# A change to a kernel

A Trainium2 kernel in raw Bass. Each change is traced through the code before it is run; then its result is given, and at the end why.

## The inputs

From the reference program:

~~~python
D_MODEL = 1024
BATCH = 1
SEQ = 256
DEPTH = 2
CHUNK = 64
N_MEM = 256
NORM_EPS = 1e-6
NEG_BIG = -1e30
GATE_CLIP = 60.0
MIX_WIDTH = D_MODEL
POOL_WIDTH = MIX_WIDTH // 2
POOL_WINDOWS = (2, 4, 8, 16)
POOL_GROUPS = len(POOL_WINDOWS)
POOL_GROUP_DIM = POOL_WIDTH // POOL_GROUPS
REC_WIDTH = MIX_WIDTH - POOL_WIDTH
REC_EXPAND = 128
REC_HEADS = REC_WIDTH // REC_EXPAND
REC_HEAD_DIM = REC_WIDTH // REC_HEADS
ATT_HEADS = 16
ATT_HEAD_DIM = MIX_WIDTH // ATT_HEADS
BAND_CHUNKS = 8
BAND = (BAND_CHUNKS + 1) * CHUNK
REL_CLIP = 256
MEM_HEADS = 4
MEM_HEAD_DIM = D_MODEL // MEM_HEADS
FF_DIM = 4 * D_MODEL
N_EVEN = (DEPTH + 1) // 2
N_ODD = DEPTH // 2
N_A_LAYERS = DEPTH // 2
N_B_LAYERS = DEPTH - N_A_LAYERS
HEAD_DIM = 64
SB_HEADS = D_MODEL // HEAD_DIM
SWA_Q_HEADS = D_MODEL // HEAD_DIM
SWA_KV_HEADS = 4
SWA_GROUP = SWA_Q_HEADS // SWA_KV_HEADS
WINDOW = 128
Q_BLOCK = 128
D_FF = 2816
ROPE_THETA = 10000.0
RMS_EPS = 1e-6
FFN_RES_SCALE = 0.5
def setup_inputs(seed=0):
    out = dict(first_inputs(seed))
    for name, value in second_inputs(seed + 1).items():
        if name != "x":
            out[name + "_2"] = value
    return out
def setup_inputs(seed=0):
    import zlib
    import numpy as np
    out = dict(_drawn_inputs(seed))
    spreads = {}
    factors = {'rec_out_gain': 2.774,
     'rel_bias': 4.163,
     'ffn1_norm_2': 8.0,
     'mix_norm_2': 8.0,
     'ffn2_norm_2': 8.0,
     'kv_norm_2': 8.0,
     'swa_sinks_2': 200.0,
     'final_norm_2': 23.749}
    for name, (base, spread) in spreads.items():
        noise = np.random.default_rng([zlib.crc32(name.encode()), seed]).standard_normal(out[name].shape)
        drawn = base * np.exp(spread * noise) if base else spread * noise
        out[name] = __import__('jax').numpy.asarray(drawn.astype(out[name].dtype))
    for name, factor in factors.items():
        out[name] = (out[name] * factor).astype(out[name].dtype)
    return out
~~~

## The kernel

This version passes the check below. Parts that the changes do not touch are left out, as marked.

~~~python
from contextlib import ExitStack
import numpy as np
import concourse.bass as bass
from concourse import mybir
P = 128
S = 256
TB = S // P
D = 1024
KT = D // P
CH = 256
RAW = 3
RING = 3
AHEAD = RING - 1
# ... lines 14 to 16 left out
REL = 256
FF = 4096
DFF = 2816
LEVELS = (64, 32, 16, 8, 4, 2, 1)
# ... lines 21 to 27 stand in the diff
TURNS_BEHIND = {4: 0, 5: 1, 6: 2, 7: 3, 8: 4, 9: 5, 11: 6, 12: 7}
CONTEXTS_BEHIND = {5: (0,), 6: (1,), 8: (2,), 9: (3,), 11: (4,), 12: (5,), 13: (6, 7)}
class Counts:
    def __init__(self, norm, rms, xn, turned, x, y, chunk, copied, hid, hid_hi, up, head, ctx, rot, front):
        self.norm, self.rms, self.xn, self.turned, self.x, self.y = norm, rms, xn, turned, x, y
        self.chunk, self.copied = chunk, copied
        self.hid, self.hid_hi, self.up, self.head, self.ctx, self.rot, self.front = hid, hid_hi, up, head, ctx, rot, front
def constants():
# ... lines 36 to 41 left out
    for m in LEVELS:
# ... lines 43 to 48 left out
        same = (i[:, None] // (2 * m)) == (i[None, :] // (2 * m))
# ... lines 50 to 87 left out
def build(nc, a, out):
# ... lines 89 to 100 left out
    with ctx:
# ... lines 102 to 106 left out
        at_h = sb("at_h", [P, KT, S], f32r)
        at_l = sb("at_l", [P, KT, S], f32r)
# ... lines 109 to 120 left out
        Y = ctx.enter_context(nc.psum_tensor("Y", [P, 4, 512], f32))
        C = ctx.enter_context(nc.psum_tensor("C", [P, 4, 512], f32))
# ... lines 123 to 128 left out
        def tiles(ap, n):
            return ap.rearrange("p (a b) -> p a b", a=n)
# ... lines 131 to 134 left out
        both = [tiles(room(4 * S), 4) for _ in range(2)]
# ... lines 136 to 147 left out
        flat = "p a b -> p (a b)"
# ... lines 149 to 184 left out
        chunk_done = sem("chunk_done")
        cols_copied = sem("cols_copied")
        up_used = sem("up_used")
        y_ready = sem("y_ready")
        squared = sem("squared")
        guessed = sem("guessed")
        x_ready = sem("x_ready")
        xn_ready = sem("xn_ready")
        xt_ready = sem("xt_ready")
        at_hi = sem("at_hi")
# ... lines 195 to 233 left out
        turned, rotated = sem("turned"), sem("rotated")
# ... lines 235 to 256 left out
        stick_cols = by_parts("sb_w_qkv_2")
        kv_cols = [("kv_w_2", None, 1, "N", "at"), ("kv_w_2", None, 0, "T", "at")]
# ... lines 259 to 272 left out
        kv_to = [wide(vt, 0), halves(kT, 0)]
# ... lines 274 to 280 left out
        net = [("norm", "at"), ("even_cols", even_cols, even_to), ("even",), ("rows", "w_out_ab", 0),
               ("meanwhile", mem_k(0) + mem_v(0), mem_k_to + v_to)]
        for l in range(2):
            if l == 1:
                net += [("meanwhile", mem_k(1)[2:], mem_k_to[2:]), ("att", "band", qkv_cols, "w_o_att"),
                        ("meanwhile", mem_v(1), v_to)]
            net += [("cols", mem_q(l), q_to), ("softmax", 4), ("rows", "w_mem_o", l)]
            net += [("meanwhile", mem_k(1)[:2], mem_k_to[:2])] if l == 0 else [("post",), ("norm", "at")]
            net += [("relu_ff", l)]
        net += [("post",), ("norm", "ahead")]
# ... lines 291 to 303 stand in the diff
            if s[0] == "norm":
                return dict(norm=1, rms=s[1] != "same", xn=2, turned=4 * (s[1] != "out"))
            if s[0] == "post":
                return dict(norm=1, rms=1, x=2)
            if s[0] == "meanwhile":
                return dict(norm=2, rms=2, x=2, xn=2, turned=4, chunk=len(s[1]), copied=len(s[1]))
            if s[0] == "add":
                return dict(x=2)
            if s[0] == "cols":
                return dict(chunk=len(s[1]), copied=len(s[1]))
            if s[0] == "even_cols":
                return dict(norm=1, rms=1, xn=2, turned=4, chunk=len(s[1]), copied=len(s[1]))
            if s[0] == "rows":
# ... lines 317 to 332 left out
        before, so_far = [], dict(norm=0, rms=0, xn=0, turned=0, x=0, y=0, chunk=0, copied=0, hid=0,
# ... lines 334 to 341 left out
        for s, at in before:
# ... lines 343 to 371 left out
        def _(sp):
# ... lines 373 to 380 left out
            for s, at in before:
# ... lines 382 to 395 left out
                elif s[0] == "relu_ff":
                    l, end = s[1], n + 2 * N_REL - 1
                    load(col("w_ff1", l, 0), n % RAW, n)
                    with nc.sync.Fori(0, (N_REL - 1) // 3) as t:
                        for j in range(3):
                            up, down = n + 1 + 2 * j, n + 2 + 2 * j
# ... lines 402 to 404 left out
                elif s[0] == "swiglu":
                    wi, wo, l, end = s[1] + "_w_in_2", s[1] + "_w_out_2", s[2], n + 3 * N_GLU - 1
# ... lines 407 to 415 left out
                elif s == ("norm", "out"):
                    for b in range(TB):
                        sp.wait_ge(xn_ready, at.xn + b + 1)
# ... lines 419 to 421 left out
        def _(pool):
# ... lines 423 to 433 left out
            for s, at in before:
# ... lines 435 to 439 left out
                if s[0] == "even_cols":
                    pool.dma_start(lb, a["rec_lb_logits"][0].partition_broadcast(P)).then_inc(lb_in, 16)
                    pool.wait_ge(chunk_done, at.chunk + 2)
                    for i in range(2):
                        pool.dma_start(pool_c[i], a["pool"][:, i * 4 * S:(i + 1) * 4 * S]).then_inc(pool_in, 16)
                    pool.wait_ge(chunk_done, at.chunk + 4)
                    for to, src in ((og, a["rec_out_gain"][0].partition_broadcast(P)),
# ... lines 447 to 449 left out
                        pool.dma_start(to, src).then_inc(even_in, 16)
                elif s[0] == "kv_cols":
                    pool.wait_ge(x_ready, at.x)
                    for to, src in ((rope[:, 0, :], a["cos"]), (rope[:, 1, :], a["sin"]), (turn_c, a["turn"]),
                                    (low_c, a["low"]), (high_c, a["high"]), (mask, a["swa"]),
                                    (sinks[:, 0:16], a["swa_sinks_2"][0].partition_broadcast(P))):
                        pool.dma_start(to, src).then_inc(swa_in, 16)
# ... lines 457 to 459 left out
                elif s[0] == "att" and s[1] == "band":
                    pool.wait_ge(x_ready, at.x)
# ... lines 462 to 464 left out
                    def load_bias(p):
# ... lines 466 to 469 left out
                        for q, keys in ((0, S), (64, 192)):
                            src = bass.AP(table.tensor, first + q, [[1, 64], [2 * REL + 1, 2], [1, keys]])
                            pool.dma_start(to[q:q + 64, :, 0:keys], src).then_inc(bias_in[p % 2], 16)
# ... lines 473 to 478 left out
                elif s[0] == "att":
                    pool.wait_ge(x_ready, at.x)
                    for to, src in ((mask[:, 0:P], a["strict"]), (suffix_c, a["suffix"]), (minus_c, a["minus"])):
                        pool.dma_start(to, src).then_inc(stick_in, 16)
                    pool.wait_ge(stick_in, 48)
                    nc.gpsimd.tensor_scalar(unseen_b[:], mask[:, 0:P], -1.0, -NEG, ALU.add, ALU.mult).then_inc(unseen_ready, 1)
# ... lines 485 to 491 left out
        def _(act):
            seq = [0]
            def again(ins):
                seq[0] += 1
                ins.then_inc(act_seq, 1)
                act.wait_ge(act_seq, seq[0])
            def exp_and_ln():
                nc.scalar.preload_act_table_set("natural_log_exp_and_others")
            def hi(n, t=None):
                if n >= N_CHUNKS:
                    return
                step = (lambda k, v: v) if t is None else (lambda k, v: t * k + v)
                act.wait_ge(loaded[n % RAW], step(6 // RAW * 16, 16 * (n // RAW + 1)))
# ... lines 505 to 514 stand in the diff
                nc.scalar.activation(stat[:, 2, j:j + 1], stat[:, 1, j:j + 1], ACT.Exp, scale=-0.5).then_inc(guessed, 1)
            def norm_guess(to, at, behind_rows=False):
                for b in range(TB):
                    if behind_rows and b == 1:
                        hi(at.chunk - 1 + AHEAD)
# ... lines 520 to 523 left out
                    else:
                        act.wait_ge(x_ready, at.x - 1 + b)
                    guess(mem_x[:, b, :] if to == "mem" else x[:, b, :], b, at)
            def norm_hi(to, at, banks, blocks=range(TB)):
                for b in blocks:
                    for h in range(2):
# ... lines 530 to 542 stand in the diff
                    act.wait_ge(kdup_ready, 1)
                    nc.scalar.activation(kdup, C[:, 2:4, :].rearrange("p a (b c) -> p (a b) c", b=2), ACT.Copy) \
                        .then_inc(kdup_copied, 1)
                if to == "out":
                    return
                if at.chunk == 0:
                    hi(0)
                norm_hi(to, at, C)
                if at.chunk == 0:
                    for n in range(1, AHEAD):
# ... lines 553 to 565 stand in the diff
                nc.scalar.activation(to[i], tiles(C[:, i % 4, :], 2), f).then_inc(cols_copied, 1)
            def part_copied(i, kind, at):
                act.wait_ge(chunk_done, at.chunk + i + 1)
                to, src, size = qkv_to[i], tiles(part_bank(i), 2), 64 ** -0.5 if PARTS[i][0] == "q" else 1.0
                if kind == "band" and PARTS[i][0] == "q":
                    to, src = backwards(to.rearrange(flat)), tiles(part_bank(i), 4)
                nc.scalar.activation(to, src, ACT.Copy, scale=size).then_inc(cols_copied, 1)
            def meanwhile(specs, to, at, behind_rows):
                then = behind_post(at)
                post(at, behind_rows)
                n = len(specs)
                for i in range(n):
                    hi(at.chunk + i + AHEAD)
                    if n > 2 and i == n - 1:
                        norm_hi("at", then, Y)
                    copied(i, specs, to, at)
                    if i == 0:
                        norm_guess("at", then)
                if n == 2:
                    norm_hi("at", then, Y)
            def cols(specs, to, at):
                for i in range(len(specs)):
                    hi(at.chunk + i + AHEAD)
                    copied(i, specs, to, at)
            def kv_cols_(to, at):
                for i in range(2):
                    hi(at.chunk + i + AHEAD)
                    if i == 1:
                        norm_hi("mem", at, C)
                    act.wait_ge(chunk_done, at.chunk + i + 1)
                    nc.scalar.activation(to[i], tiles(Y[:, 2 + i, :], 2), ACT.Copy).then_inc(cols_copied, 1)
            def rows(at, first):
                for i in range(first, 3):
                    hi(at.chunk + i + AHEAD)
            def front_out(at):
                act.wait_ge(front_turned, at.front + 1)
                return nc.scalar.activation(hid_h[:, 0, :], C[:, 0, :], ACT.Copy)
            def relu_ff(at, same):
                n = at.chunk
                def units(j, t=None):
                    step = (lambda v: v) if t is None else (lambda v: t * 3 + v)
                    act.wait_ge(chunk_done, n + 2 * j if t is None else t * 6 + (n + 2 * j))
                    nc.scalar.activation(relu[j % 3], C[:, j % 3, :], ACT.Relu).then_inc(cols_copied, 1)
                    act.wait_ge(cols_copied, step(at.copied + j + 1))
                    nc.scalar.activation(full[j % 3], relu[j % 3], ACT.Square)
                    nc.scalar.activation(hid_h[:, j % 3, :], relu[j % 3], ACT.Square).then_inc(hid_hi, 1)
                hi(n + AHEAD)
                act.wait_ge(chunk_done, n + 1)
                nc.scalar.activation(relu[0], front_bank(same), ACT.Relu).then_inc(cols_copied, 1)
                act.wait_ge(cols_copied, at.copied + 1)
                nc.scalar.activation(full[0], relu[0], ACT.Square).then_inc(front_ready, 1)
                hi(n + 1 + AHEAD)
                front_out(at).then_inc(hid_hi, 1)
                units(1)
                hi(n + 2 + AHEAD)
                def two(j, t=None):
                    hi(n + 1 + 2 * j + AHEAD, t)
                    units(j + 1, t)
                    hi(n + 2 + 2 * j + AHEAD, t)
                with nc.scalar.Fori(0, REL_TURNS) as t:
                    for j in range(1, 4):
# ... lines 627 to 633 stand in the diff
                    step = (lambda k, v: v) if t is None else (lambda k, v: t * k + v)
                    act.wait_ge(chunk_done, step(6, n + 3 * j))
                    nc.scalar.activation(relu[j % 2], C[:, 2 * (j % 2), :], ACT.Silu).then_inc(cols_copied, 1)
                hi(n + AHEAD)
                act.wait_ge(chunk_done, n + 1)
                nc.scalar.activation(relu[0], Y[:, 0, :], ACT.Silu).then_inc(cols_copied, 1)
                hi(n + 1 + AHEAD)
                def three(j, t=None):
                    b = n + 2 + 3 * j + AHEAD
                    hi(b, t)
# ... lines 644 to 646 left out
                    hi(b + 1, t)
                    hi(b + 2, t)
                three(0)
                with nc.scalar.Fori(0, GLU_TURNS) as t:
                    for j in range(1, 3):
# ... lines 652 to 658 stand in the diff
                else:
                    act.wait_ge(probs_used, at.head + (i + 1 if kind == "mem" else 2 * i + 2))
                if kind == "mem":
                    nc.scalar.activation(at_h[:, 2 * i:2 * i + 2, :], tiles(ctx_bank(kind, i), 2), ACT.Copy).then_inc(ctx_hi, 1)
                elif kind == "band":
                    nc.scalar.activation(tiles(att_pair(0, i), 2), backwards(att_bank(i)), ACT.Copy).then_inc(ctx_hi, 1)
                elif kind == "stick":
                    nc.scalar.activation(att_pair(0, i), att_bank(i), ACT.Copy).then_inc(ctx_hi, 1)
                else:
                    nc.scalar.activation(at_h[:, i, :], ctx_bank(kind, i), ACT.Copy).then_inc(ctx_hi, 1)
            def softmax(heads, at):
                h0 = at.head
                for i in range(heads + 4):
# ... lines 672 to 680 left out
                    if 2 <= i < heads + 2:
# ... lines 682 to 685 left out
                        nc.scalar.activation(pT[k % 2], C[:, 2 + k % 2, :], ACT.Copy).then_inc(probs_copied, 1)
# ... lines 687 to 721 left out
            def att(kind, at):
# ... lines 723 to 767 left out
            def even(at):
# ... lines 769 to 784 left out
                again(nc.scalar.activation(h_stat[:, 1, :], h_stat[:, 0, :], ACT.Ln, bias=eps[:, 0:1], scale=1.0 / P))
                nc.scalar.activation(h_stat[:, 2, :], h_stat[:, 1, :], ACT.Exp, scale=-0.5).then_inc(rec_guessed, 1)
                hi(at.chunk + AHEAD)
                for b in range(TB):
                    act.wait_ge(rec_turned, b + 1)
                    nc.scalar.activation(at_h[:, 4:8, b * P:(b + 1) * P], tiles(C[:, b, :], 4), ACT.Copy).then_inc(rec_hi, 1)
                hi(at.chunk + 1 + AHEAD)
# ... lines 792 to 802 stand in the diff
                    post(at, behind)
                elif s[0] in ("cols", "q_cols"):
                    cols(s[1], s[2], at)
                elif s[0] == "kv_cols":
# ... lines 807 to 809 left out
                elif s[0] == "rows":
                    rows(at, 2 if s[1] == "w_out_ab" else 0)
                elif s[0] == "relu_ff":
                    relu_ff(at, net[i - 1][0] == "meanwhile")
                elif s[0] == "swiglu":
                    swiglu(at)
# ... lines 816 to 827 left out
        def _(dve):
            V = nc.vector
            seq = [0]
            def again(ins):
                seq[0] += 1
                ins.then_inc(dve_seq, 1)
                dve.wait_ge(dve_seq, seq[0])
            def lo(n, t=None):
                if n >= N_CHUNKS:
                    return
                dve.wait_ge(hi_split, n + 1 if t is None else t * 6 + (n + 1))
                V.tensor_tensor(w_lo[:, n % RING, :], raw[:, n % RAW, :], w_hi[:, n % RING, :].bitcast(f32),
                                ALU.subtract).then_inc(lo_split, 1)
            def newton(guess, mean, scratch):
                again(V.tensor_tensor(scratch[0], guess, guess, ALU.mult))
# ... lines 843 to 869 stand in the diff
                    for k in range(2):
                        dve.wait_ge(at_hi, at.turned + 2 * b + k + 1)
                        part = (slice(None), slice(4 * k, 4 * k + 4), slice(b * P, (b + 1) * P))
                        V.tensor_tensor(l[part], tiles(banks[:, 2 * b + k, :], 4), h[part].bitcast(f32),
                                        ALU.subtract).then_inc(at_lo, 1)
            def norm(to, at):
                norm_scale(to, at)
                if to == "out":
                    return
                if at.chunk == 0:
                    lo(0)
                norm_lo(to, at, C, [0])
                if at.chunk > 0:
                    lo(at.chunk - 1 + AHEAD)
                norm_lo(to, at, C, [1])
# ... lines 885 to 892 stand in the diff
                for b in range(TB):
                    if behind_lo and b == 1:
                        lo(at.chunk - 1 + AHEAD)
# ... lines 896 to 920 stand in the diff
                post(at, True)
                for i in range(n):
                    lo(at.chunk + i + AHEAD)
                    if i == 0:
                        norm_scale("at", then)
                    if i == n - 1:
                        norm_lo("at", then, Y)
            def add(factor, at, blocks=range(TB)):
                for b in blocks:
                    if b == 0:
                        dve.wait_ge(y_ready, at.y)
                    else:
                        dve.wait_ge(chunk_done, at.chunk)
                    V.scalar_tensor_tensor(x[:, b, :], Y[:, 2 * b:2 * b + 2, :].rearrange(flat), factor, x[:, b, :],
                                           ALU.mult, ALU.add).then_inc(x_ready, 1)
# ... lines 936 to 941 left out
            def relu_ff(at):
                n = at.chunk
                def units(j, t=None):
                    dve.wait_ge(hid_hi, at.hid_hi + j + 1 if t is None else t * 3 + (at.hid_hi + j + 1))
# ... lines 946 to 961 left out
            def swiglu(at):
                n = at.chunk
                def units(j, t=None):
                    step = (lambda k, v: v) if t is None else (lambda k, v: t * k + v)
                    dve.wait_ge(chunk_done, step(6, n + 3 * j + 1))
                    dve.wait_ge(cols_copied, step(2, at.copied + j + 1))
# ... lines 968 to 975 left out
                dve.wait_ge(chunk_done, n + 2)
                dve.wait_ge(cols_copied, at.copied + 1)
# ... lines 978 to 992 left out
            def contexts(i, at, kind):
                dve.wait_ge(ctx_hi, at.ctx + i + 1)
                if kind == "mem":
                    V.tensor_tensor(at_l[:, 2 * i:2 * i + 2, :], tiles(ctx_bank(kind, i), 2),
                                    at_h[:, 2 * i:2 * i + 2, :].bitcast(f32), ALU.subtract).then_inc(ctx_lo, 1)
# ... lines 998 to 1027 left out
            def maxima(kind, p, at, bank):
# ... lines 1029 to 1047 left out
                if kind == "swa":
# ... lines 1049 to 1051 left out
                    V.tensor_tensor(tiles(a_stat[:, 3, four], 2), m, sink[0], ALU.add).then_inc(scores_max, 2)
# ... lines 1053 to 1081 left out
            def keeps(p):
                for h in (2 * p, 2 * p + 1):
# ... lines 1084 to 1086 left out
                    V.scalar_tensor_tensor(pair_pr[p % 3][:, h % 2, :], stick_bank(h)[:, 0:SEEN], 0.0, band_sc[h % 4],
                                           ALU.max, ALU.add).then_inc(keep_ready, 1)
            def att(kind, at):
# ... lines 1090 to 1108 left out
            def rope_(t, c, done, bank=None):
                turned_to = Y[:, c if bank is None else bank, :]
                cos, sin = (rope[:, i:i + 1, :].broadcast_to([P, 2, S]) for i in range(2))
                dve.wait_ge(turned, done + c + 1)
# ... lines 1113 to 1116 left out
                V.tensor_tensor(halves(t, c), tiles(rot[0], 2), tiles(rot[1], 2), ALU.add).then_inc(rotated, 1)
# ... lines 1118 to 1133 left out
            def even_cols_(n, at):
                f = f_t.rearrange(flat)
                by_block = lambda t: t[:, None, :].broadcast_to([P, TB, 512])
                for i in range(n):
# ... lines 1138 to 1146 left out
                    elif i == 3:
                        dve.wait_ge(cols_copied, at.copied + 4)
# ... lines 1149 to 1167 left out
                    elif i == 8:
                        dve.wait_ge(gates_ln, 1)
                        dve.wait_ge(keys_shared, 1)
                        V.tensor_tensor(f, soft_f, xn[:, 0, :], ALU.add).then_inc(decays_ready, 1)
            def even(at):
# ... lines 1173 to 1210 left out
                for b in range(TB):
                    r = h_stat[:, 6, 4 * b:4 * b + 4][:, :, None].broadcast_to([P, 4, P])
                    again(V.tensor_tensor(tiles(xn[:, b, 0:512], 4), tiles(C[:, 2 + b, :], 4), r, ALU.mult))
                    V.tensor_tensor(xn[:, b, 0:512], xn[:, b, 0:512], g_t[:, b, :], ALU.mult).then_inc(rec_normed, 1)
                lo(at.chunk + AHEAD)
                for b in range(TB):
                    dve.wait_ge(rec_hi, b + 1)
                    part = (slice(None), slice(4, 8), slice(b * P, (b + 1) * P))
                    V.tensor_tensor(at_l[part], tiles(C[:, b, :], 4), at_h[part].bitcast(f32), ALU.subtract).then_inc(rec_lo, 1)
                lo(at.chunk + 1 + AHEAD)
            for i, (s, at) in enumerate(before):
                if s == ("norm", "same"):
                    rope_keys(at)
                elif s == ("norm", "ahead"):
                    (last, last_at) = before[i - 1]
# ... lines 1226 to 1232 stand in the diff
                    norm(s[1], at)
                elif s[0] == "post":
                    post(at)
                elif s[0] == "add":
                    add(s[1], at)
# ... lines 1238 to 1241 left out
                elif s[0] == "kv_cols":
# ... lines 1243 to 1257 left out
                elif s[0] == "att":
                    att(s[1], at)
                elif s[0] == "even":
                    even(at)
        @block.tensor
        def _(pe):
# ... lines 1264 to 1270 stand in the diff
                    if j == 1:
                        split_ready(n)
                    elif j == 0:
                        pe.wait_ge(hi_split, n + 1)
                    for k in range(KT):
                        if j != 1 and k % 4 == 0:
# ... lines 1277 to 1288 stand in the diff
                for b in range(TB):
                    for k in range(2):
                        last = nc.tensor.transpose(C[:, 0, k * S + b * P:k * S + (b + 1) * P],
                                                   full[0][:, b * S + k * P:b * S + (k + 1) * P], ident[:])
                last.then_inc(front_turned, 1)
            def col_chunk(n, kind, h, l, bank, t=None, split=None, some=range(2)):
                split_ready(n, t)
                if split is not None:
                    pe.wait_ge(at_lo, split + 1)
                wh, wl = (w[:, n % RING, :].rearrange("p (k c) -> p k c", k=KT) for w in (w_hi, w_lo))
                for i in some:
                    part = slice(i * P, (i + 1) * P)
                    to = bank[:, i * S:(i + 1) * S]
                    if kind == "T":
                        passes = [((wh[:, k, part], h[:, k, :]), (wh[:, k, part], l[:, k, :]), (wl[:, k, part], h[:, k, :]))
                                  for k in range(KT)]
                    else:
                        passes = [((h[:, k, part], wh[:, k, :]), (h[:, k, part], wl[:, k, :]), (l[:, k, part], wh[:, k, :]))
# ... lines 1307 to 1310 left out
                    for step, (k, j) in enumerate(order):
                        if split is not None and step % 4 == 0 and (kind == "N" or i == 0) and step // KT != 1:
                            pe.wait_ge(at_hi if step < KT else at_lo, split + (2 * i if kind == "N" else 2) + k // 4 + 1)
                        last = mm(to, *passes[k][j], start=step == 0, stop=step == 3 * KT - 1)
                if 1 in some:
                    last.then_inc(chunk_done, 1)
            def row_chunk(n, h, l, first, end, t=None, blocks=range(TB)):
                split_ready(n, t)
                wh, wl = (w[:, n % RING, :].rearrange("p (k c) -> p k c", k=2) for w in (w_hi, w_lo))
                for b in blocks:
                    for k in range(2):
                        part = slice(b * P, (b + 1) * P)
                        for still, moving, j in ((h[k], wh, 0), (h[k], wl, 1), (l[k], wh, 2)):
                            for half in range(2):
                                last = mm(Y[:, 2 * b + half, :], still[:, part], moving[:, k, half * 512:(half + 1) * 512],
                                          start=first and k == 0 and j == 0, stop=end and k == 1 and j == 2)
                    if b == 1:
                        last.then_inc(chunk_done, 1)
                    elif end:
                        last.then_inc(y_ready, 1)
            def cols(specs, at, some=None):
                for i in range(len(specs)) if some is None else some:
                    kind, src = specs[i][3:]
                    if i >= 4:
                        pe.wait_ge(cols_copied, at.copied + i - 3)
                    h, l = (mem_h, mem_l) if src == "mem" else (at_h, at_l)
                    col_chunk(at.chunk + i, kind, h, l, C[:, i % 4, :], split=at.turned - 4 if src == "at" and i == 0 else None)
            def meanwhile(specs, at, blocks):
                n = len(specs) if len(specs) == 2 else len(specs) - 1
                pe.wait_ge(cols_copied, at.copied)
                cols(specs, at, range(n))
                then = behind_post(at)
                norm(then, Y, blocks=blocks)
                cols(specs, at, range(n, len(specs)))
            def rows(at, some, of=None):
# ... lines 1346 to 1357 left out
            def turn_block(b, ready, banks):
                pe.wait_ge(xn_ready, ready)
# ... lines 1360 to 1364 left out
            def norm(at, banks, doubled=False, warm=False, blocks=range(TB)):
                for b in blocks:
                    if doubled and b == 1:
                        pe.wait_ge(kdup_copied, 1)
                    elif warm and b == 1:
                        stay_warm(WARM_BLOCK)
                    turn_block(b, at.xn + b + 1, banks)
            def stay_warm(n):
                for _ in range(n):
                    mm(C[:, 3, :], zeros[:, 0:P], zeros[:], start=True, stop=True)
            def hidden(slot):
                return [[t[:, slot, k * S:(k + 1) * S] for k in range(2)] for t in (hid_h, hid_l)]
            def relu_ff(at, same):
# ... lines 1378 to 1386 stand in the diff
                col_chunk(n + 1, "T", at_h, at_l, C[:, 1, :], some=[0])
                front_turn(at)
                col_chunk(n + 1, "T", at_h, at_l, C[:, 1, :], some=[1])
                down(0)
                with nc.tensor.Fori(0, REL_TURNS) as t:
                    for j in range(1, 4):
                        up(j + 1, t)
# ... lines 1394 to 1418 stand in the diff
                front_turn(at)
                col_chunk(n + 3, "T", h, l, C[:, 3, :])
                if at.rot > 0:
                    pe.wait_ge(rotated, at.rot)
                down(0)
                with nc.tensor.Fori(0, GLU_TURNS) as t:
                    for j in range(1, 3):
                        gate_up(j + 1, t)
# ... lines 1427 to 1434 stand in the diff
                h0 = at.head
                pe.wait_ge(cols_copied, at.copied)
                for i in range(heads + 3):
                    if i < heads:
# ... lines 1439 to 1487 left out
            def pairs(at):
                h0 = at.head
                pe.wait_ge(cols_copied, at.copied)
# ... lines 1491 to 1527 left out
            def att(kind, specs, at):
# ... lines 1529 to 1535 left out
                for j in range(14):
                    if j < 12:
                        if j >= 2:
                            pe.wait_ge(cols_copied, c0 + j - 1)
# ... lines 1540 to 1543 left out
                    else:
                        if j == 12:
                            pe.wait_ge(cols_copied, c0 + 12)
                            pe.wait_ge(ctx_lo, at.ctx + 5)
                        att_rows(j - 12)
                    for p in CONTEXTS_BEHIND.get(j, ()):
                        pe.wait_ge(cols_copied, c0 + PARTS.index(f"v{p // 2}") + 1)
                        pe.wait_ge(weights_ready if kind == "stick" else probs_copied, (0 if kind == "stick" else at.head) + 2 * p + 2)
                        if p in (5, 6):
                            pe.wait_ge(weights_ready if kind == "stick" else scores_scaled, 14 if kind == "stick" else at.head + 16)
# ... lines 1554 to 1556 left out
                    if j in SCORES_BEHIND:
                        p = SCORES_BEHIND[j]
                        pe.wait_ge(cols_copied, c0 + PARTS.index(f"k{p // 2}") + 1)
# ... lines 1560 to 1565 left out
                    if j in TURNS_BEHIND:
                        if kind == "stick":
# ... lines 1568 to 1573 left out
            def rope_(t, c, bank):
                mm(Y[:, bank, :], turn_c, halves(t, c), start=True, stop=True).then_inc(turned, 1)
            def rope_keys(at):
                pe.wait_ge(cols_copied, at.copied)
                pe.wait_ge(swa_in, 16 * 7)
                rope_(kT, 0, 2)
            def kv_cols_(at):
                n = at.chunk
                front_one(n, Y[:, 2, :], at, C)
                col_chunk(n + 1, "T", at_h, at_l, Y[:, 3, :], some=[0])
                norm(at, C)
                col_chunk(n + 1, "T", at_h, at_l, Y[:, 3, :], some=[1])
            def q_cols_(specs, at):
                n = len(specs)
                for i in range(n + 1):
                    if i < n:
                        cols(specs, at, [i])
                    if i >= 1:
                        pe.wait_ge(cols_copied, at.copied + i)
# ... lines 1593 to 1599 left out
            def even_cols_(specs, at):
                for i in range(len(specs)):
# ... lines 1602 to 1604 left out
                    elif i == 6:
                        pe.wait_ge(at_lo, at.turned + 4)
                        pe.wait_ge(pool_in, 32)
                        pe.wait_ge(cols_copied, at.copied + 6)
# ... lines 1609 to 1626 left out
            def even(at):
                pe.wait_ge(decays_ready, 1)
                pe.wait_ge(keys_copied, 1)
                for l in range(2 + len(LEVELS)):
# ... lines 1631 to 1642 left out
                    if l == 0:
                        pe.wait_ge(cols_copied, at.copied)
# ... lines 1645 to 1669 left out
                rows(at, range(2))
# ... lines 1671 to 1676 left out
            pe.wait_ge(ident_in, 16)
            pe.wait_ge(setup, 1)
            for (s, at), last, after in zip(before, [None] + net, net[1:] + [None]):
                if s[0] == "norm" and s[1] not in ("out", "same"):
# ... lines 1681 to 1687 stand in the diff
                        double(at)
                    blockwise = after[0] in ("relu_ff", "swiglu", "kv_cols", "att")
                    norm(at, C, len(s) > 2, s[1] == "at" and not blockwise, range(1 if blockwise else TB))
                elif s[0] == "meanwhile":
                    meanwhile(s[1], at, range(1 if after[0] == "relu_ff" else TB))
                elif s[0] == "cols":
                    cols(s[1], at)
                elif s[0] == "rows":
                    if s[1] == "w_out_ab":
                        rows(at, range(2, 4))
                    else:
                        rows(at, range(4), "mem" if s[1] == "w_mem_o" else "pair")
# ... lines 1700 to 1733 left out
~~~

## The check

Each version is built for the chip and then run in the instruction-level simulator with its race detector on. The run must end, and the outputs must be finite and agree with the reference within bounds. A version can fail by a data race, a semaphore race, a deadlock, NaN or inf, wrong values, a read of memory that it has not written, or a refusal by the build. The simulator fills memory that was never written with NaN and refuses most reads of bytes that still belong to an earlier tile.

## Change 1, to the kernel above

~~~diff
--- before.py
+++ after.py
@@ -21,7 +21,7 @@
 POOL_WINDOWS = (2, 4, 8, 16)
 GATE_CLIP = 60.0
 N_NORMS = 24
-WARM_START, WARM_POST, WARM_ADD, WARM_BLOCK = 20, 21, 8, 3
+WARM_START, WARM_POST, WARM_ADD, WARM_AHEAD, WARM_BLOCK = 20, 21, 8, 12, 3
 PAIRS = 8
 PARTS = ("v0", "q0", "k0", "q1", "k1", "q2", "k2", "v1", "q3", "k3", "v2", "v3")
 SCORES_BEHIND = {3: 0, 4: 1, 5: 2, 6: 3, 7: 4, 8: 5, 10: 6, 11: 7}
@@ -291,13 +291,13 @@
         for l in range(2):
             net += [("swiglu", "ffn1", l), ("add", 0.5)]
             if l == 0:
-                net += [("norm", "at"), ("att", "stick", stick_cols, "sb_w_o_2")]
+                net += [("norm", "ahead"), ("att", "stick", stick_cols, "sb_w_o_2")]
             else:
                 net += [("norm", "at", "double"), ("q_cols", q_cols, q_to), ("pairs",),
                         ("rows", "swa_w_o_2", 0)]
             net += [("add", 1.0), ("norm", "ahead"), ("swiglu", "ffn2", l), ("add", 0.5)]
             if l == 0:
-                net += [("norm", "at"), ("kv_cols", kv_cols, kv_to), ("norm", "same")]
+                net += [("norm", "ahead"), ("kv_cols", kv_cols, kv_to), ("norm", "same")]
         net += [("norm", "out")]
         N_REL, N_GLU = FF // CH, DFF // CH
         def counts(s):
@@ -505,10 +505,10 @@
                 if n >= RING:
                     act.wait_ge(chunk_done, step(6, n - RING + 1))
                 nc.scalar.activation(w_hi[:, n % RING, :], raw[:, n % RAW, :], ACT.Copy).then_inc(hi_split, 1)
-            def guess(src, b, at):
+            def guess(src, b, at, shift=0):
                 j = 2 * at.rms + b
                 nc.scalar.activation(xn[:, b, :], src, ACT.Square, accum_out=stat[:, 0, j:j + 1]).then_inc(squared, 1)
-                act.wait_ge(squared, j + 1)
+                act.wait_ge(squared, j + 1 + shift)
                 ln = nc.scalar.activation(stat[:, 1, j:j + 1], stat[:, 0, j:j + 1], ACT.Ln, bias=eps[:, 1:2], scale=4.0 / D)
                 nc.scalar.activation(stat[:, 3, j:j + 1], stat[:, 0, j:j + 1], ACT.Identity, bias=eps[:, 2:3], scale=-4.0 / D)
                 again(ln)
@@ -530,13 +530,29 @@
                         act.wait_ge(xt_ready, at.turned + 2 * b + h + 1)
                         nc.scalar.activation((mem_h if to == "mem" else at_h)[:, 4 * h:4 * h + 4, b * P:(b + 1) * P],
                                              tiles(banks[:, 2 * b + h, :], 4), ACT.Copy).then_inc(at_hi, 1)
-            def norm_ahead(at, behind_rows):
-                for b in range(TB):
-                    act.wait_ge(x_ready, at.x - 1 + b)
-                    guess(x[:, b, :], b, at)
-                    if behind_rows and b == 0:
-                        hi(at.chunk - 1 + AHEAD)
-                    norm_hi("at", at, C, [b])
+            def x_guess(b, at, shift=0):
+                act.wait_ge(x_ready, at.x - 1 + b)
+                guess(x[:, b, :], b, at, shift)
+            def y_guess(b, at, shift=0):
+                if b == 0:
+                    act.wait_ge(y_ready, at.y)
+                else:
+                    act.wait_ge(chunk_done, at.chunk)
+                guess(Y[:, 2 * b:2 * b + 2, :], b, at, shift)
+            def add_ahead(then):
+                x_guess(0, then)
+                hi(then.chunk - 1 + AHEAD)
+                norm_hi("at", then, C, [0])
+                x_guess(1, then)
+                norm_hi("at", then, C, [1])
+            def post_ahead(at, then):
+                y_guess(0, at)
+                hi(then.chunk - 1 + AHEAD)
+                x_guess(0, then, -1)
+                y_guess(1, at, 1)
+                norm_hi("at", then, C, [0])
+                x_guess(1, then)
+                norm_hi("at", then, C, [1])
             def norm(to, at, double, behind_rows):
                 norm_guess(to, at, behind_rows)
                 if double:
@@ -553,13 +569,9 @@
                         hi(n)
             def post(at, behind_rows):
                 for b in range(TB):
-                    if b == 0:
-                        act.wait_ge(y_ready, at.y)
-                    else:
-                        if behind_rows:
-                            hi(at.chunk - 1 + AHEAD)
-                        act.wait_ge(chunk_done, at.chunk)
-                    guess(Y[:, 2 * b:2 * b + 2, :], b, at)
+                    if behind_rows and b == 1:
+                        hi(at.chunk - 1 + AHEAD)
+                    y_guess(b, at)
             def copied(i, specs, to, at):
                 act.wait_ge(chunk_done, at.chunk + i + 1)
                 f = ACT.Silu if specs is even_cols and i < 2 else ACT.Copy
@@ -627,7 +639,6 @@
                         two(j, t)
                 for j in range(1 + 3 * REL_TURNS, N_REL - 1):
                     two(j)
-                hi(n + 2 * N_REL - 1 + AHEAD)
             def swiglu(at):
                 n = at.chunk
                 def gate(j, t=None):
@@ -652,7 +663,6 @@
                         three(j, t)
                 for j in range(1 + 2 * GLU_TURNS, N_GLU - 1):
                     three(j)
-                hi(n + 3 * N_GLU - 1 + AHEAD)
             def contexts(i, at, kind):
                 if kind == "stick":
                     act.wait_ge(weights_used, 2 * i + 2)
@@ -792,11 +802,13 @@
             act.wait_ge(setup, 1)
             exp_and_ln()
             for i, (s, at) in enumerate(before):
-                behind = net[i - 2 if net[i - 1][0] == "add" else i - 1][0] in ("rows", "att")
-                if s == ("norm", "same"):
+                behind = net[i - 2 if net[i - 1][0] == "add" else i - 1][0] in ("rows", "att", "relu_ff", "swiglu")
+                if s == ("norm", "same") or s[0] == "post" and net[i + 1] == ("norm", "ahead"):
                     continue
+                elif s == ("norm", "ahead") and net[i - 1][0] == "post":
+                    post_ahead(before[i - 1][1], at)
                 elif s == ("norm", "ahead"):
-                    norm_ahead(at, behind)
+                    add_ahead(at)
                 elif s[0] == "norm":
                     norm(s[1], at, len(s) > 2, behind)
                 elif s[0] == "post":
@@ -843,27 +855,27 @@
                 again(V.tensor_tensor(scratch[0], scratch[0], mean, ALU.mult))
                 again(V.tensor_scalar(scratch[1], scratch[0], -0.5, 1.5, ALU.mult, ALU.add))
                 again(V.tensor_tensor(scratch[2], guess, scratch[1], ALU.mult))
-            def rms(b, at):
+            def rms(b, at, shift):
                 j = 2 * at.rms + b
                 guess, v4, part, r = (stat[:, k, j:j + 1] for k in (2, 3, 4, 6))
-                dve.wait_ge(guessed, j + 1)
+                dve.wait_ge(guessed, j + 1 + shift)
                 again(V.scalar_tensor_tensor(part, guess, v4, guess, ALU.mult, ALU.mult))
                 again(V.scalar_tensor_tensor(r, part, 3.0, guess, ALU.add, ALU.mult))
-            def scaled(src, b, at, same=False):
+            def scaled(src, b, at, same=False, shift=0):
                 j = 2 * at.rms + b
                 if same:
                     j -= 2
                 else:
-                    rms(b, at)
+                    rms(b, at, shift)
                 if at.norm == 0:
                     dve.wait_ge(first_gain_in, 16)
                 else:
                     dve.wait_ge(gains_in[at.norm % 2], 16 * ((at.norm + 1) // 2))
                 return V.scalar_tensor_tensor(xn[:, b, :], src, stat[:, 6, j:j + 1], gain[:, at.norm % 2, :], ALU.mult, ALU.mult)
-            def norm_scale(to, at, blocks=range(TB)):
+            def norm_scale(to, at, blocks=range(TB), shift=0):
                 for b in blocks:
                     src = mem_x[:, b, :] if to == "mem" else x[:, b, :]
-                    scaled(src, b, at, to == "same").then_inc(xn_ready, 1)
+                    scaled(src, b, at, to == "same", shift).then_inc(xn_ready, 1)
             def norm_lo(to, at, banks, blocks=range(TB)):
                 h, l = (mem_h, mem_l) if to == "mem" else (at_h, at_l)
                 for b in blocks:
@@ -885,8 +897,8 @@
                 if at.chunk == 0:
                     for n in range(1, AHEAD):
                         lo(n)
-            def post_scale(b, at):
-                again(scaled(Y[:, 2 * b:2 * b + 2, :].rearrange(flat), b, at))
+            def post_scale(b, at, shift=0):
+                again(scaled(Y[:, 2 * b:2 * b + 2, :].rearrange(flat), b, at, shift=shift))
             def post_add(b):
                 V.tensor_tensor(x[:, b, :], x[:, b, :], xn[:, b, :], ALU.add).then_inc(x_ready, 1)
             def post(at, behind_lo=False):
@@ -896,25 +908,22 @@
                     post_scale(b, at)
                     post_add(b)
             def post_ahead(at, then):
-                lo(then.chunk - 1 + AHEAD)
                 post_scale(0, at)
                 post_add(0)
-                post_scale(1, at)
-                norm_scale("at", then, [0])
+                lo(then.chunk - 1 + AHEAD)
+                norm_scale("at", then, [0], -1)
+                post_scale(1, at, 1)
+                norm_lo("at", then, C, [0])
                 post_add(1)
-                norm_lo("at", then, C, [0])
                 norm_scale("at", then, [1])
                 norm_lo("at", then, C, [1])
-            def add_ahead(factor, at, then, behind_rows):
+            def add_ahead(factor, at, then):
                 add(factor, at, [0])
-                if not behind_rows:
-                    lo(then.chunk - 1 + AHEAD)
                 norm_scale("at", then, [0])
                 add(factor, at, [1])
                 norm_lo("at", then, C, [0])
-                if behind_rows:
-                    lo(then.chunk - 1 + AHEAD)
                 norm_scale("at", then, [1])
+                lo(then.chunk - 1 + AHEAD)
                 norm_lo("at", then, C, [1])
             def meanwhile(n, at):
                 then = behind_post(at)
@@ -1226,7 +1235,7 @@
                     if last[0] == "post":
                         post_ahead(last_at, at)
                     else:
-                        add_ahead(last[1], last_at, at, net[i - 2][0] in ("rows", "att"))
+                        add_ahead(last[1], last_at, at)
                 elif s[0] in ("post", "add") and net[i + 1] == ("norm", "ahead"):
                     continue
                 elif s[0] == "norm":
@@ -1264,7 +1273,7 @@
             mm = nc.tensor.matmul
             def split_ready(n, t=None):
                 pe.wait_ge(lo_split, n + 1 if t is None else t * 6 + (n + 1))
-            def front_part(n, h, l, b, to, split, passes=range(3)):
+            def front_part(n, h, l, b, to, split, passes=(0, 2, 1)):
                 wh, wl = (w[:, n % RING, :].rearrange("p (k c) -> p k c", k=KT) for w in (w_hi, w_lo))
                 part = slice(b * P, (b + 1) * P)
                 for j in passes:
@@ -1277,12 +1286,12 @@
                             pe.wait_ge(at_hi if j == 0 else at_lo, split + 2 * b + k // 4 + 1)
                         still, moving = ((h, wh), (h, wl), (l, wh))[j]
                         last = mm(to[:, b * S:(b + 1) * S], still[:, k, part], moving[:, k, :],
-                                  start=j == 0 and k == 0, stop=j == 2 and k == KT - 1)
+                                  start=j == 0 and k == 0, stop=j == 1 and k == KT - 1)
                 return last
             def front_one(n, to, at, banks):
-                front_part(n, at_h, at_l, 0, to, at.turned - 4, range(2))
+                front_part(n, at_h, at_l, 0, to, at.turned - 4, (0, 2))
                 turn_block(1, at.xn, banks)
-                front_part(n, at_h, at_l, 0, to, at.turned - 4, [2])
+                front_part(n, at_h, at_l, 0, to, at.turned - 4, (1,))
                 front_part(n, at_h, at_l, 1, to, at.turned - 4).then_inc(chunk_done, 1)
             def front_turn(at):
                 pe.wait_ge(front_ready, at.front + 1)
@@ -1378,9 +1387,10 @@
                 n = at.chunk
                 def up(j, t=None):
                     col_chunk(n + 2 * j - 1, "T", at_h, at_l, C[:, j % 3, :], t)
-                def down(j, t=None, end=False):
+                def down(j, t=None, blocks=range(TB)):
                     pe.wait_ge(hid_lo, at.hid + j + 1 if t is None else t * 3 + (at.hid + j + 1))
-                    row_chunk(n + 2 * N_REL - 1 if end else n + 2 * j + 2, *hidden(j % 3), t is None and j == 0, end, t)
+                    end = j == N_REL - 1
+                    row_chunk(n + 2 * N_REL - 1 if end else n + 2 * j + 2, *hidden(j % 3), t is None and j == 0, end, t, blocks)
                 if same:
                     pe.wait_ge(cols_copied, at.copied)
                 front_one(n, front_bank(same), at, Y if same else C)
@@ -1394,25 +1404,29 @@
                         down(j, t)
                 for j in range(1 + 3 * REL_TURNS, N_REL - 1):
                     up(j + 1)
-                    down(j)
-                down(N_REL - 1, end=True)
+                    if j < N_REL - 2:
+                        down(j)
+                for b in range(TB):
+                    for j in (N_REL - 2, N_REL - 1):
+                        down(j, None, [b])
             def swiglu(at, same):
                 n = at.chunk
                 h, l = (mem_h, mem_l) if same else (at_h, at_l)
                 def gate_up(j, t=None):
                     col_chunk(n + 3 * j - 1, "T", h, l, C[:, 2 * (j % 2), :], t)
                     col_chunk(n + 3 * j, "T", h, l, C[:, 2 * (j % 2) + 1, :], t)
-                def down(j, t=None, end=False):
+                def down(j, t=None, blocks=range(TB)):
                     pe.wait_ge(hid_lo, at.hid + j + 1 if t is None else t * 2 + (at.hid + j + 1))
-                    row_chunk(n + 3 * N_GLU - 1 if end else n + 3 * j + 4, *hidden(j % 2), t is None and j == 0, end, t)
+                    end = j == N_GLU - 1
+                    row_chunk(n + 3 * N_GLU - 1 if end else n + 3 * j + 4, *hidden(j % 2), t is None and j == 0, end, t, blocks)
                 split = at.turned - 4
                 front_part(n, h, l, 0, Y[:, 0, :], split)
                 if same:
                     rope_keys(at)
-                front_part(n + 1, h, l, 0, Y[:, 1, :], split, range(2))
+                front_part(n + 1, h, l, 0, Y[:, 1, :], split, (0, 2))
                 if not same:
                     turn_block(1, at.xn, C)
-                front_part(n + 1, h, l, 0, Y[:, 1, :], split, [2])
+                front_part(n + 1, h, l, 0, Y[:, 1, :], split, (1,))
                 front_part(n, h, l, 1, Y[:, 0, :], split).then_inc(chunk_done, 1)
                 front_part(n + 1, h, l, 1, Y[:, 1, :], split).then_inc(chunk_done, 1)
                 col_chunk(n + 2, "T", h, l, C[:, 2, :])
@@ -1427,8 +1441,11 @@
                         down(j, t)
                 for j in range(1 + 2 * GLU_TURNS, N_GLU - 1):
                     gate_up(j + 1)
-                    down(j)
-                down(N_GLU - 1, end=True)
+                    if j < N_GLU - 2:
+                        down(j)
+                for b in range(TB):
+                    for j in (N_GLU - 2, N_GLU - 1):
+                        down(j, None, [b])
             def half_of(t, h):
                 return t[64 * (h % 2):64 * (h % 2) + 64, h // 2, :]
             def softmax(heads, at):
@@ -1681,7 +1698,7 @@
                     if last is None:
                         stay_warm(WARM_START)
                     elif last[0] == "post":
-                        stay_warm(WARM_POST)
+                        stay_warm(WARM_AHEAD if s[1] == "ahead" else WARM_POST)
                     elif last[0] == "add" and s[1] == "at":
                         stay_warm(WARM_ADD)
                     if len(s) > 2:
~~~

### Trace

1. The hunks, in order.
 - Constants: `WARM_AHEAD` = 12 is added.
 - `net`: the norms before `att stick` and before `kv_cols` change from "at" to "ahead".
 - ACT `guess`: the `squared` wait takes a shift.
 - ACT: `norm_ahead` becomes `x_guess`, `y_guess`, `add_ahead` and `post_ahead` (`xn`, Y, C banks 0-3, `guessed`, `at_hi`).
 - ACT `post` uses `y_guess`; the last `hi` of `relu_ff` and of `swiglu` is removed.
 - ACT dispatch: `behind` now also covers relu_ff and swiglu, and a post before an ahead norm is skipped.
 - DVE: `rms`, `scaled`, `norm_scale` and `post_scale` take a shift; `post_ahead` and `add_ahead` are reordered, moving `lo`.
 - PE `front_part`: pass order becomes (0, 2, 1), with stop on j == 1; `front_one` and `swiglu` follow.
 - PE `down`: the last two chunks run block by block (Y banks 0-1, then 2-3).
 - PE warm-up before an ahead norm that follows a post: 12 matmuls.

2. Is any `hi` lost or doubled? In `relu_ff` with N = 16, `two(14)` issues `hi(n+31)` and `hi(n+32)`; the removed one is `hi(n+33)`. After relu_ff come either `post_ahead`, with `hi(then.chunk - 1 + AHEAD)` = n+33, or a post or meanwhile whose `behind` is now true, giving the same number. After a post, a norm "at" sees net[i-1] = "post", so it adds none. In swiglu, N = 11, `three(9)` ends at `hi(n+33)` and the removed one is `hi(n+34)`; `add_ahead` or `norm_guess` with `behind_rows` issues it. For ("norm", "out") the index reaches N_CHUNKS and `hi` returns. Each chunk is converted once.

3. Can the block-wise tail deadlock? The relu trips are j = 1..14; at j = 14 `up(15)` is chunk n+29 and `down(14)` is skipped. Then b = 0 runs chunks n+30 and n+31 and raises `y_ready`; b = 1 runs both and raises `chunk_done` twice. Before b = 0 ends, `hi(n+31)` must have passed: it waits for chunk n+28, `down(13)`, which is finished. Moved `hi(n+33)` waits `chunk_done` n+31, chunk n+30, raised in the b = 1 part, which needs nothing from ACT. It also overwrites the ring slot of chunk n+30 only then. Hidden slots are 14 % 3 = 2 and 15 % 3 = 0; for swiglu 9 % 2 = 1 and 10 % 2 = 0. They are distinct, and `start` is true only at j == 0. No cycle appears.

4. Do the shifts match? With r = `at.rms` of the post, ACT raises `guessed` in the order y0, x0, y1, x1, as values 2r+1 to 2r+4. DVE waits: `post_scale(0)` 2r+1; `norm_scale([0], -1)` has j = 2r+2, so 2r+2; `post_scale(1, at, 1)` has j = 2r+1, so 2r+3; `norm_scale([1])` 2r+4. The `squared` waits agree. `xn[:, 0, :]` is rewritten by `x_guess(0)` only after `x_ready` from `post_add(0)`, which was its reader. That closes.

5. Does the new pass order stall PE? Pass 2 of block 0 waits on `at_lo` before `turn_block(1)`. DVE `norm_lo` for block 0 needs only block 0's `at_hi`, and everything before it (`add(1)` or `post_scale(1)`, needing `chunk_done`) depends on PE work already issued. `front_part(n+1, ..., (0, 2))` needs `hi` of then.chunk+1, which ACT issues before `norm_hi`. `split_ready(n+1)` comes after `turn_block(1)`, and DVE does `norm_scale([1])` before that `lo`. Start is j == 0 and stop is j == 1, the true last pass. No stall.

6. Which Y banks does the consumer of the ahead norm write first, now that `kv_cols` uses it? The producer is the layer-0 ffn2 swiglu: block 0 in Y banks 0-1, block 1 in banks 2-3. DVE `add_ahead` runs `add(factor, at, [0])`, `norm_scale("at", then, [0])`, `add(factor, at, [1])`, `norm_lo(..., [0])`. `add` for b = 1 reads `Y[:, 2 * b:2 * b + 2, :]`, banks 2 and 3, and follows `xn_ready` of block 0. For a swiglu consumer the front goes to `Y[:, 0, :]` and `Y[:, 1, :]`, banks which `add` block 0 has finished reading.

7. `kv_cols_` instead begins `front_one(n, Y[:, 2, :], at, C)`. Its first pass writes bank 2 with start set, on all 128 partitions. Its waits are `hi_split` for chunk n and `at_hi` at split + 1 and split + 2. Is `at_hi` of block 0 ordered after `add` block 1? ACT `add_ahead` issues `x_guess(0, then)`, waiting only for `x_ready` of block 0, then `hi`, then `norm_hi("at", then, C, [0])`, waiting `xt_ready` from `turn_block(0)`. That in turn waits `xn_ready` of block 0, raised before `add` block 1. The wait on the second `x_ready` is in `x_guess(1, then)`, after `norm_hi` of block 0.

8. Does another wait order it? The first wait that implies `add` block 1 is `at_lo` of block 0 (DVE `norm_lo` follows `add` in the queue), and it guards pass 2, after the eight matmuls of pass 0. The Pool's `pool.wait_ge(x_ready, at.x)` guards its DMAs, not PE. Formerly, with "at", `norm_guess` waited for both `x_ready` counts before any `norm_hi`, so `at_hi` carried the order. The PE dispatch line for kv_cols and the inside of `turn_block` are left out; the printed `kv_cols_` holds no `x_ready` wait.

9. So a PE write into Y bank 2 and the DVE read of bank 2 by `add` block 1 are unordered. The Trainium skill's PSUM page states that a TensorE write and a VectorE access on one bank and quadrant at the same time raise `PSUM_COLLISION`, and that the hardware does not arbitrate. The overlap is also a write over bytes still to be read.

10. The stick `att` took the same change; its first bank and waits are in left-out lines, so nothing is decided there. `stay_warm(WARM_AHEAD)` writes C bank 3 only after relu_ff, whose units use C banks 0-2, so it closes.

11. Weighing: counts, ring slots and queue order hold. The fault is the missing order between `add` block 1 and the front of `kv_cols` in bank 2, present on every schedule as an unordered pair. Wrong values would be only a consequence. The forecast is that the race detector reports the access to Y.

Verdict before the run: it fails with a data race (chance of passing: 8 in 100).

### Result

The version failed with a data race.

~~~text
PsumBankConflict: PSUM bank conflict (core 0): PE WRITE(Y) and the earlier DVE READ(Y) both use PSUM bank 2, partitions 0-31, and nothing orders them: the earlier instruction is DVE instruction #717 and engine PE is only synchronized with DVE instructions through #716.
Prior Instruction I-3850 : DVE TensorScalarPtr wait:S[chunk_done]>=208 out=[dt.float32@x_set+1024:[[2048, 128], [1, 1024]]] in=[dt.float32@Y_set+1024:[[2048, 128], [1, 1024]], 0.5, dt.float32@x_set+1024:[[2048, 128], [1, 1024]]] op0=AluOpType.mult reverse0=False op1=AluOpType.add reverse1=False apply_transpose=False is_tensor_scalar_addr=False is_scalar_tensor_tensor=True is_tensor_tensor_scan=False negate_second_output=False  update:S[x_ready]++1
Current Instruction I-11250 :  PE Matmult wait:S[at_hi]>=41 out=[dt.float32@Y_set+1024:[[2048, 128], [1, 256]]] in=[dt.float32r@w_hi_set+2048:[[6144, 128], [1, 256]], dt.float32r@at_h_set:[[2048, 128], [1, 128]]] start_tensor_calc=True stop_tensor_calc=False tile_size=(128, 128) tile_position=(0, 0) 
~~~

## Trying a fix

Steps 7 to 9 found it. DVE #717, waiting `chunk_done` >= 208, is `add` block 1 reading Y bank 2; PE's matmul, waiting only `at_hi` >= 41, is the first of `kv_cols_`. One repair is to make PE await block 1's `x_ready`.

~~~diff
--- before.py
+++ after.py
@@ -1597,4 +1597,5 @@
             def kv_cols_(at):
                 n = at.chunk
+                pe.wait_ge(x_ready, at.x)
                 front_one(n, Y[:, 2, :], at, C)
                 col_chunk(n + 1, "T", at_h, at_l, Y[:, 3, :], some=[0])
~~~

`at.x` counts both increments of the preceding `add`, so bank 2 is written after its read, and bank 3 is covered too. The increment needs only `chunk_done` from PE work already issued and block 0's scaling, so no cycle appears. All `x_ready` increments come from DVE in order. The stick `att` comes earlier in the program and drew no message, so it is likely clean. A hidden fault in left-out `kv_cols` code remains the main risk. Chance of passing: 87 in 100.

The patched version passed the check.

The run confirms that PE's wait on both `x_ready` counts clears the conflict; the patched version was not run on a chip. It cures the fault and keeps the norm "ahead". It gives up the overlap of block 0's pass 0 in `kv_cols_` with `add` block 1. The cause says "waiting only `at_hi` >= 41", but `pe.wait_ge(hi_split, n + 1)` also stands before that matmul. The stick `att` was judged on left-out lines.

## Why change 1 failed

The message says that the two both use PSUM bank 2 and that nothing orders them; the Trainium skill's PSUM page states that a TensorE write and a VectorE read of one bank and quadrant at once is a collision, which the hardware does not arbitrate, and that the read mostly returns wrong data. Under the old "at", `norm_guess` waited for both `x_ready` counts before any `norm_hi`, so the wait on `at_hi` carried the order. On hardware the results can be wrong whenever the two overlap.

The trace in hindsight. The forecast was right, and for the right cause. Steps 6 to 8 decided it, and the message names the pair they found.

Step 5 is false for one path: "DVE does `norm_scale([1])` before that `lo`" holds in `add_ahead`, but in `post_ahead` `lo(then.chunk - 1 + AHEAD)` stands before `norm_scale("at", then, [0], -1)`. No stall follows, since ACT issues the matching `hi` before `x_guess(0, then, -1)`.

Step 10 left stick `att` open on left-out lines; the patched version keeps that norm "ahead" and passes the check. The runs named no second fault.

To carry over. When a norm is changed to release block 0 before block 1's residual add, check which PSUM banks that add still reads against every bank the next stage writes, and whether some wait before each write to a shared bank is ordered after the add.
